# A change to a kernel

A Trainium2 kernel in Tile. Each change is traced through the code before it is run; then its result is given, and at the end why.

## The inputs

From the reference program:

~~~python
D_MODEL = 1024
BATCH = 1
SEQ = 1024
DEPTH = 1
PLE_DIM = 256
RMS_EPS = 1e-6
RET_HEADS = 8
RET_HEAD_DIM = 64
RET_WIDTH = RET_HEADS * RET_HEAD_DIM
RET_CHUNK = 128
RET_GN_EPS = 1e-5
ROPE_BASE = 10000.0
RWKV_HEADS = 8
RWKV_HEAD_DIM = 64
RWKV_WIDTH = RWKV_HEADS * RWKV_HEAD_DIM
DECAY_LORA = 64
AAA_LORA = 64
GATE_LORA = 128
RWKV_GN_EPS = 64e-5
L2_EPS = 1e-12
PEER_HEADS = 8
PEER_N_KEYS = 128
PEER_N_EXPERTS = PEER_N_KEYS * PEER_N_KEYS
PEER_QUERY_DIM = 256
PEER_HALF = PEER_QUERY_DIM // 2
PEER_TOPK = 16
PEER_TOKEN_BLOCK = 128
RET_SIZES = (RET_WIDTH, RET_WIDTH, RET_WIDTH, RET_WIDTH)
RWKV_SIZES = (RWKV_WIDTH, RWKV_WIDTH, RWKV_WIDTH, DECAY_LORA, AAA_LORA, GATE_LORA)
GATE_SIZES = (D_MODEL, D_MODEL)
RET_COLS = sum(RET_SIZES)
RWKV_COLS = sum(RWKV_SIZES)
GATE_COLS = sum(GATE_SIZES)
IN_COLS = RET_COLS + RWKV_COLS + GATE_COLS
kernel_name = 'hybrid_retention_rwkv7_peer_block'
~~~

The reference program's inputs, by name, type and shape:

~~~text
x: float32 [1, 1024, 1024]
p: float32 [1, 1, 1024, 256]
g_mix: float32 [1, 1024]
w_in: float32 [1, 1024, 5888]
ret_gn_g: float32 [1, 512]
rwkv_mu: float32 [1, 1792]
rwkv_w0: float32 [1, 512]
rwkv_w_up: float32 [1, 64, 512]
rwkv_a0: float32 [1, 512]
rwkv_a_up: float32 [1, 64, 512]
rwkv_g_up: float32 [1, 128, 512]
rwkv_k_k: float32 [1, 512]
rwkv_k_a: float32 [1, 512]
rwkv_r_k: float32 [1, 8, 64]
rwkv_gn_g: float32 [1, 512]
rwkv_gn_b: float32 [1, 512]
w_ret_br: float32 [1, 512, 1024]
w_rwkv_br: float32 [1, 512, 1024]
w_o: float32 [1, 1024, 1024]
g_ffn: float32 [1, 1024]
w_pq: float32 [1, 1024, 2048]
peer_sub_keys: float32 [1, 8, 2, 128, 128]
peer_u: float32 [1, 16384, 1024]
peer_v: float32 [1, 16384, 1024]
g_ple: float32 [1, 1024]
w_ple_gate: float32 [1, 1024, 1024]
w_ple_up: float32 [1, 256, 1024]
g_final: float32 [1024]
~~~

## The kernel

This version passes the check below. Parts that the changes do not touch are left out, as marked.

~~~python
import math
from contextlib import ExitStack
import numpy as np
import concourse.bass as bass
import concourse.tile as tile
from concourse import mybir
F32 = mybir.dt.float32
F16 = mybir.dt.float16
F32R = mybir.dt.float32r
BF16 = mybir.dt.bfloat16
I32 = mybir.dt.int32
U32 = mybir.dt.uint32
AF = mybir.ActivationFunctionType
ALU = mybir.AluOpType
AX = mybir.AxisListType
PSUM = bass.MemoryType.PSUM
P = 128
D = 1024
S = 1024
T = 256
NB = T // 128
NC = T // 64
NP = S // T
KAPPA = math.exp(-0.5)
LOWEST = -3.0e38
RET0, RWKV0, GATE0 = 0, 2048, 3840
def _blockdiag(b):
    z = np.zeros((128, 128), np.float32)
    z[:64, :64] = b
    z[64:, 64:] = b
    return z
def make_consts():
    parts, off = [], {}
    def add(name, a):
        off[name] = (sum(p.shape[1] for p in parts), a.shape[1])
        parts.append(np.ascontiguousarray(a, np.float32))
    i = np.arange(128)
    t = np.arange(64)
    one = np.ones((64, 64), np.float32)
    add("ident", np.eye(128))
    add("iota", np.tile(np.arange(128)[None], (128, 1)))
    persistent = sum(p.shape[1] for p in parts)
    gam = 1.0 - 2.0 ** (-5.0 - np.arange(8))
    add("rdec", np.repeat(gam ** 128, 64).reshape(4, 128).T)
    add("i2", np.vstack([np.eye(64)] * 2))
    add("bones", _blockdiag(one))
    add("hsel", np.repeat(np.eye(2), 64, 0))
    add("cent", _blockdiag(np.eye(64) - 1.0 / 64))
    add("scanm", np.tile((np.arange(256) % 64 != 0)[None], (128, 1)))
    def lvl(l):
        return ((t[:, None] // (2 * l) == t[None, :] // (2 * l))
                & (t[:, None] % (2 * l) >= l) & (t[None, :] % (2 * l) < l)).astype(np.float32)
    masks = sum(p.shape[1] for p in parts)
    add("causT", i[:, None] <= i[None, :])
    lt = (t[None, :] < t[:, None])
    add("mAM", np.vstack([np.hstack([one, lt])] * 2))
    le = (t[:, None] <= t[None, :])
    add("mBN", np.vstack([np.hstack([one, le])] * 2))
    add("mBase", np.vstack([np.hstack([one, one]), np.hstack([one, le])]))
    for l in (1, 2, 4, 8, 16, 32):
        add(f"lvl{l}", _blockdiag(lvl(l)))
# ... lines 62 to 69 left out
    rot = cs.transpose(0, 1, 3, 2, 4).reshape(S, 4 * 256).astype(f4)
    return np.concatenate(parts, 1), off, (persistent, masks), rot
VEC = [("g_mix", 8), ("g_ffn", 8), ("g_ple", 8), ("rwkv_mu", 14), ("rwkv_w0", 4), ("rwkv_a0", 4),
       ("rwkv_k_k", 4), ("rwkv_k_a", 4), ("rwkv_r_k", 4), ("rwkv_gn_g", 4), ("rwkv_gn_b", 4)]
VOFF = {}
# ... lines 75 to 78 left out
NVEC = _o
def bcast_rows(ap, n):
    return bass.AP(tensor=ap.tensor, offset=ap.offset, ap=[[0, P], [1, n]])
class Builder:
    def __init__(self, ctx, tc, ins, out, off, npers, dbg=None):
        self.ctx, self.tc, self.nc = ctx, tc, tc.nc
        self.i, self.out, self.off, (self.npers, self.nmask) = ins, out, off, npers
        self.dbg = dbg or {}
        self.uid = 0
        self.ph = "s"
    def nm(self, s):
        self.uid += 1
        return f"{self.ph}.{s}_{self.uid}"
    def dump(self, key, ap, dst_slice=None):
        if key in self.dbg:
            d = self.dbg[key]
            self.nc.sync.dma_start(d if dst_slice is None else dst_slice(d), ap)
    def setup(self):
        nc, tc = self.nc, self.tc
        self.q = nc.scalar if self.cfg["mq"] else nc.sync
        self.cp = self.ctx.enter_context(tc.tile_pool(name="cp", bufs=1))
        cp = self.cp
        self.cpers = cp.tile([P, self.npers], F32, name="cpers")
        self.q.dma_start(self.cpers, self.i["c_misc"][:, :self.npers])
        self.ident = self.cpers[:, 0:128]
        self.iota = self.cpers[:, 128:256]
        self.iota16 = cp.tile([P, 16], F16, name="iota16")
        nc.vector.tensor_copy(self.iota16, self.iota[:, 0:16])
        self.iota8 = cp.tile([P, 128, 8], BF16, name="iota8")
        nc.vector.tensor_copy(self.iota8, self.iota[:, :, None].to_broadcast([P, 128, 8]))
        self.vt = cp.tile([P, NVEC], F32, name="vt")
        self.rw_state = cp.tile([64, 4, 128], F32, name="rw_state")
        self.ret_state = cp.tile([P, 4, 128], F32, name="ret_state")
        nc.vector.memset(self.rw_state, 0.0)
        nc.vector.memset(self.ret_state, 0.0)
        self.omu = cp.tile([P, 14], F32, name="omu")
        self.zlast = cp.tile([P, 14], F32, name="zlast")
        nc.vector.memset(self.zlast, 0.0)
        self.oka = cp.tile([P, 4], F32, name="oka")
        self.x1d = tc.dram_tile([S, D], F32, name="x1d")
        self.h2d = tc.dram_tile([S, D], F32, name="h2d")
        self.idsd = tc.dram_tile([S, 128], I32, name="idsd")
        self.gated = tc.dram_tile([S, 128], F32, name="gated")
        self.wd = tc.dram_tile([S, 128], F32, name="wd")
        self.x2d = tc.dram_tile([S, D], F32, name="x2d")
# ... lines 124 to 128 left out
        self.skd = tc.dram_tile([P, 16, 128], F32, name="skd")
        self.ijd = tc.dram_tile([P, 2, S], F32, name="ijd")
    def v(self, name, k=0):
        c = VOFF[name] + k
        return self.vt[:, c:c + 1]
    def const(self, name):
        o, n = self.off[name]
        if o >= self.nmask:
            return self.cmask[:, o - self.nmask:o - self.nmask + n]
        return self.cmix[:, o - self.npers:o - self.npers + n]
    def open_mixers(self):
        nc, tc = self.nc, self.tc
        mctx = self.mctx = ExitStack()
        def pool(name, bufs, **kw):
            return mctx.enter_context(tc.tile_pool(name=name, bufs=bufs, **kw))
        self.mc = pool("mc", 1)
        self.wk = pool("wk", 2)
        self.ps = pool("psmm", 4, space=PSUM)
        self.pt = self.pf
        self.pb = (2, 2, 2)
        self.stm = 0
        ncols = self.i["c_misc"].shape[1]
        self.cmix = self.mc.tile([P, self.nmask - self.npers], F32, name="cmix")
        self.q.dma_start(self.cmix, self.i["c_misc"][:, self.npers:self.nmask])
        self.cmask = self.mc.tile([P, ncols - self.nmask], BF16, name="cmask")
# ... lines 154 to 172 left out
        for k in range(2):
            RB1 = mc.tile([P, NC, 256], F32, name=f"RB1_{k}")
            RB2 = mc.tile([P, NC, 256], F32, name=f"RB2_{k}")
            for t in (RB1, RB2):
                nc.gpsimd.memset(t[:, :, 0:128], 0.0)
                nc.vector.tensor_copy(t[:, :, 128:192], i2[:, None, :].to_broadcast([P, NC, 64]))
            self.opsets.append((RB1, RB2))
        skr = self.i["peer_sub_keys"][0].rearrange("h c k d -> k (h c) d")
        for q in range(4):
# ... lines 182 to 187 left out
            st = self.st([P, 4, 128], "M")
            nc.scalar.copy(st.rearrange("p a b -> p (a b)"), pt)
            self.q.dma_start(self.skd[:, q * 4:q * 4 + 4, :], st)
    def flat(self, name):
        ap = self.i[name]
        n = 1
        for s_ in ap.shape:
            n *= s_
        return bass.AP(tensor=ap.tensor, offset=ap.offset, ap=[[1, n]])
    def mm(self):
        return self.ps.tile([P, 512], F32, tag="mm", name=self.nm("mm"), bufs=self.pb[0])
    def pr(self):
        return self.ps.tile([P, 512], F32, tag=f"pr{self.stm}", name=self.nm("pr"), bufs=self.pb[1])
    def st(self, shape, tag, dtype=F32):
        return self.wk.tile(shape, dtype, tag=f"{tag}{self.stm}", name=self.nm(tag), bufs=1)
    def pf(self):
        return self.ps.tile([P, 512], F32, tag="pf", name=self.nm("pf"), bufs=self.pb[2])
    def weights(self, src):
        nc, wp = self.nc, self.wp
        kc, n = src.shape[0] // P, src.shape[1]
        size, braw, bhi = self.wcfg
        step = min(kc, size // n)
        out = []
        for k0 in range(0, kc, step):
            raw = wp.tile([P, size], F32, tag="raw", name=self.nm("raw"), bufs=braw)
            hi = wp.tile([P, size], F32R, tag="whi", name=self.nm("whi"), bufs=bhi)
            lo = wp.tile([P, size], F32R, tag="wlo", name=self.nm("wlo"), bufs=bhi)
            rv, hv, lv = (t[:, :step * n].rearrange("p (k n) -> p k n", k=step) for t in (raw, hi, lo))
            nc.sync.dma_start(rv, src[k0 * P:(k0 + step) * P, :].rearrange("(k p) n -> p k n", p=P))
            with self.tc.high_priority():
                nc.scalar.copy(hv, rv)
                nc.vector.tensor_sub(lv, rv, hv)
            out += [(hv[:, k], lv[:, k]) for k in range(step)]
        return out
    def plain(self, src):
        kc, n = src.shape[0] // P, src.shape[1]
        size, bufs = self.wcfg[:2]
        step = min(kc, size // n)
        out = []
        for k0 in range(0, kc, step):
            raw = self.wp.tile([P, size], F32, tag="raw", name=self.nm("raw"), bufs=bufs)
            rv = raw[:, :step * n].rearrange("p (k n) -> p k n", k=step)
            self.nc.sync.dma_start(rv, src[k0 * P:(k0 + step) * P, :].rearrange("(k p) n -> p k n", p=P))
            out += [rv[:, k] for k in range(step)]
        return out
    def mm4(self, out, terms):
        for j, (l, r) in enumerate(terms):
            self.nc.tensor.matmul(out, l, r, start=(j == 0), stop=(j == len(terms) - 1))
    def mm3(self, out, terms):
        n = len(terms)
        for j, (lh, ll, rh, rl) in enumerate(terms):
            self.nc.tensor.matmul(out, lh, rh, start=(j == 0), stop=False)
            self.nc.tensor.matmul(out, lh, rl, start=False, stop=False)
            self.nc.tensor.matmul(out, ll, rh, start=False, stop=(j == n - 1))
    def rstd(self, x, eps=1e-6, n=D):
        nc, pool = self.nc, self.npool
        junk = pool.tile([P, D], BF16, tag="stage", name=self.nm("junk"), bufs=3 if pool is self.h1 else 1)
        st = pool.tile([P, 2], F32, tag="st", name=self.nm("st"), bufs=4)
        nc.scalar.activation(junk, x, AF.Square, accum_out=st[:, 0:1])
        nc.vector.tensor_scalar(st[:, 0:1], st[:, 0:1], 1.0 / n, eps, op0=ALU.mult, op1=ALU.add)
        self.rsqrt(st[:, 1:2], st[:, 0:1], pool=pool)
        return st[:, 1:2]
    def rsqrt(self, y, x, wide=None, pool=None):
        V = self.nc.vector
        n = x.shape[-1]
        t = pool.tile([P, n], F32, tag=f"rsq{n}", name=self.nm("rsq"), bufs=2) if pool else self.st([P, n], f"rsq{n}")
        V.tensor_scalar(y.bitcast(I32), x.bitcast(I32), -0.5, 1597463007.0, op0=ALU.mult, op1=ALU.add)
        for step in range(3):
            V.tensor_mul(t, x, y)
            V.scalar_tensor_tensor(t, t, -0.5, y, op0=ALU.mult, op1=ALU.mult)
            if wide is None or step < 2:
                V.scalar_tensor_tensor(y, t, 1.5, y, op0=ALU.add, op1=ALU.mult)
            else:
                sh = list(wide.shape)
                V.scalar_tensor_tensor(wide, t[:, :, None].to_broadcast(sh), 1.5, y[:, :, None].to_broadcast(sh),
                                       op0=ALU.add, op1=ALU.mult)
    def to_T(self, xs, gname, hi, lo):
        nc = self.nc
        for kc in range(8):
            pt = self.mm()[:, :T]
            for tb in range(NB):
                nc.tensor.transpose(pt[:, tb * 128:(tb + 1) * 128], xs[tb][:, kc * 128:(kc + 1) * 128], self.ident)
            g = self.v(gname, kc)
            nc.scalar.activation(hi[:, kc, :], pt, AF.Copy, scale=g)
            nc.vector.scalar_tensor_tensor(lo[:, kc, :], pt, g, hi[:, kc, :], op0=ALU.mult, op1=ALU.subtract)
    def project(self, t0, n):
        self.ph = f"P{t0}"
        nc, h1 = self.nc, self.h1
        self.t0, self.n = t0, n
        self.chunk = n if n <= 512 else n // 2
        hT = [h1.tile([P, 8, n], F32R, tag=f"hT{k}", name=self.nm("hT")) for k in range(2)]
        self.rgn = h1.tile([P, 512], F32, tag="rgn", name=self.nm("rgn"))
        self.q.dma_start(self.rgn, bcast_rows(self.flat("ret_gn_g"), 512))
        self.lora = h1.tile([P, 512], F32, tag="lora", name=self.nm("lora"))
        self.q.dma_start(self.lora[0:64], self.i["rwkv_w_up"][0])
        self.q.dma_start(self.lora[64:128], self.i["rwkv_a_up"][0])
        self.gup = h1.tile([P, 512], F32, tag="gup", name=self.nm("gup"))
        self.q.dma_start(self.gup, self.i["rwkv_g_up"][0])
        for b2 in range(n // T):
            xs = []
            for tb in range(NB):
                self.stm = tb
                x = self.st([P, D], "FQ")
                r0 = t0 + b2 * T + tb * 128
                self.q.dma_start(x, self.i["x"][0, r0:r0 + 128, :])
                r = self.rstd(x)
# ... lines 294 to 297 left out
    def columns(self, w):
        for c0 in range(0, self.n, self.chunk):
            tt = slice(c0, c0 + self.chunk)
            pz = self.mm()[:, :self.chunk]
            self.mm3(pz, [(*w[kc], self.hT[0][:, kc, tt], self.hT[1][:, kc, tt]) for kc in range(8)])
            yield slice(self.t0 + c0, self.t0 + c0 + self.chunk), pz
    def stage(self, bufs=3):
        return self.h1.tile([P, 512], F32, tag="stage", name=self.nm("stage"), bufs=bufs)
    def project_rwkv(self):
        self.ph = f"Pw{self.t0}"
# ... lines 308 to 340 left out
    def project_gates(self, cts):
        self.ph = f"Pg{self.t0}"
        nc = self.nc
        w_in = self.i["w_in"][0]
        for ct in cts:
            w = self.weights(w_in[:, GATE0 + ct * 128:GATE0 + ct * 128 + 128])
            for tt, pz in self.columns(w):
                o = self.stage()[:, :self.chunk]
                nc.scalar.activation(o, pz, AF.Sigmoid)
                self.q.dma_start(self.gd[ct % 8, :, ct // 8, tt], o)
    def project_ret(self, cts):
        self.ph = f"Pr{self.t0}"
        nc, wk, hT = self.nc, self.wk, self.hT
        w_in = self.i["w_in"][0]
        for ct in cts:
            w = self.weights(w_in[:, ct * 256:ct * 256 + 256])
            cs = slice(ct * 256, ct * 256 + 256)
            for tb in range(self.n // 128):
# ... lines 359 to 363 left out
                if ct < 4:
                    rt = self.h1.tile([P, 2, 128], F32, tag="rot", name=self.nm("rot"), bufs=2)
# ... lines 366 to 382 left out
    def retention(self, hf):
        self.ph = f"T{hf}"
        nc = self.nc
        R = self.ret_state
        for tb in range(NB):
# ... lines 388 to 453 left out
    def rwkv(self, hf):
        for p in range(4):
            self.rwkv_pair(hf, p)
    def rwkv_pair(self, hf, p):
        self.ph = f"R{hf}{p}"
# ... lines 459 to 461 left out
        V = nc.vector
        tt = slice(hf * T, hf * T + T)
        def wT(tag):
            return self.st([P, T], tag)
        def c3(ap):
            return ap.rearrange("p (c t) -> p c t", c=NC)
        def load(j, tag):
            t = wT(tag)
            self.q.dma_start(t, self.zsd[j, p, :, tt])
            return t
        zr, zk, zv, cs, a = (load(j, t) for j, t in enumerate(("zr", "zkk", "zvv", "cs", "aa")))
        V.tensor_tensor_scan(cs, self.const("scanm"), cs, 0.0, op0=ALU.mult, op1=ALU.add)
        E = self.st([P, NC, 65], "E")
# ... lines 475 to 490 left out
        k2 = wT("t1")
# ... lines 492 to 500 left out
        ST = self.st([P, NC + 1, 2, 64], "ST")
# ... lines 502 to 510 left out
        PC = self.st([64, 2, NC], "PC")
        nc.scalar.copy(PC.rearrange("p h c -> p (h c)"), pc[0:64, :2 * NC])
        FQ = self.rwkv_group(self.opsets[p % 2])
# ... lines 514 to 526 left out
        Y = wT("t1")
        nc.scalar.copy(Y, pY)
        self.dump("orwkv", Y, lambda d: d[p * 128:p * 128 + 128, tt])
        po = self.pr()[:, :T]
        nc.tensor.matmul(po, self.const("cent"), Y, start=True, stop=True)
        oc = wT("t2")
        nc.scalar.copy(oc, po)
        sq = wT("t1")
        nc.scalar.activation(sq, po, AF.Square)
# ... lines 536 to 538 left out
        V.tensor_mul(oc, oc, load(5, "zkk"))
        self.dump("yrwkv", oc, lambda d: d[p * 128:p * 128 + 128, tt])
        self.q.dma_start(self.yd[:, 4 + p, tt], oc)
    def head_rsqrt(self, sq, op, guard, scale=1.0):
        nc = self.nc
        pn = self.pr()
        for tb in range(NB):
# ... lines 546 to 552 left out
        for tb in range(NB):
# ... lines 554 to 557 left out
    def rwkv_group(self, ops):
        nc = self.nc
        RB1, RB2 = ops
        V = nc.vector
        def g4(tag):
            return self.st([P, NC, 128], tag)
        def bc(m, n):
            return m[:, None, :].to_broadcast([P, n, 128])
        def j4(t):
            return t.rearrange("p (j n) -> p j n", j=NC)
        M, LT, AM, BN = g4("M"), g4("LT"), g4("AM"), g4("BN")
        for half in range(2):
            p1, p2 = self.pr(), self.pr()
            sl = slice(half * 2, half * 2 + 2)
            for j in range(2):
                c = half * 2 + j
                nc.tensor.matmul(p1[:, j * 256:j * 256 + 256], RB2[:, c, 0:128], RB1[:, c, :], start=True, stop=True)
                nc.tensor.matmul(p2[:, j * 256:j * 256 + 256], RB1[:, c, 0:128], RB2[:, c, :], start=True, stop=True)
# ... lines 576 to 579 left out
            V.tensor_mul(BN[:, sl], q2[:, :, 128:256], bc(self.const("mBN"), 2))
            nc.scalar.copy(LT[:, sl], q2[:, :, 0:128])
        V.tensor_add(M, M, bc(self.ident, NC))
        for l in (2, 4, 8, 16, 32):
            X = g4("X")
# ... lines 585 to 587 left out
            MT = g4("MT")
            pt = self.pr()
            for j in range(NC):
                nc.tensor.transpose(pt[:, j * 128:j * 128 + 128], M[:, j], self.ident)
            nc.scalar.copy(MT.rearrange("p j n -> p (j n)"), pt)
            V.tensor_mul(X, j4(px), bc(self.const(f"lvl{l}"), NC))
            pm = self.pr()
# ... lines 595 to 600 left out
        Z = BN
        nc.scalar.copy(Z.rearrange("p j n -> p (j n)"), pz)
        FQ = self.st([P, 2, NC, 128], "FQ")
        r = [slice(0, 64), slice(64, 128)]
        for h in range(2):
            pb = self.pr()
# ... lines 607 to 612 left out
    def branches(self, u):
        self.ph = f"M{u}"
        nc, big = self.nc, self.big
        t0, n = self.cfg["mf"][u]
        yT = big.tile([P, 8, n], F32, tag="yT", name=self.nm("yT"))
        self.q.dma_start(yT, self.yd[:, :, t0:t0 + n])
        mT = big.tile([P, 8, n], F32, tag="mT", name=self.nm("mT"))
        wr, ww = self.i["w_ret_br"][0], self.i["w_rwkv_br"][0]
        for dt in range(8):
            dc = slice(dt * 128, dt * 128 + 128)
            sg = big.tile([P, 2, n], F32, tag="sg", name=self.nm("sg"), bufs=2)
            self.q.dma_start(sg, self.gd[dt, :, :, t0:t0 + n])
            w = self.plain(wr[:, dc]) + self.plain(ww[:, dc])
            for b in range(2):
# ... lines 627 to 631 left out
    def w_out(self, u, mT):
        self.ph = f"O{u}"
        nc, big = self.nc, self.big
        t0, n = self.cfg["mf"][u]
        wo = self.i["w_o"][0]
        xs = []
        for tb in range(n // 128):
            x = big.tile([P, D], F32, tag=f"x1_{tb}", name=self.nm("x1"))
            self.q.dma_start(x, self.i["x"][0, t0 + tb * 128:t0 + tb * 128 + 128, :])
            xs.append(x)
        for ct in range(4):
            cs = slice(ct * 256, ct * 256 + 256)
            w = self.plain(wo[:, cs])
            for tb in range(n // 128):
                tt = slice(tb * 128, tb * 128 + 128)
                po = self.mm()[:, :256]
                self.mm4(po, [(mT[:, kc, tt], w[kc]) for kc in range(8)])
                nc.vector.tensor_add(xs[tb][:, cs], xs[tb][:, cs], po)
        for tb in range(n // 128):
            self.dump("x1", xs[tb], lambda d: d[t0 + tb * 128:t0 + tb * 128 + 128, :])
        return xs
    def norm2(self, u, xs):
        self.ph = f"N{u}"
        nc, big = self.nc, self.big
        V = nc.vector
        t0, n = self.cfg["mf"][u]
        hT = big.tile([P, 8, n], F32, tag="h2T" if n <= T else "yT", name=self.nm("h2T"))
        for tb in range(n // 128):
            rows = slice(t0 + tb * 128, t0 + tb * 128 + 128)
            self.q.dma_start(self.x1d[rows, :], xs[tb])
            r = self.rstd(xs[tb])
            h2 = big.tile([P, D], F32, tag="row", name=self.nm("h2"))
# ... lines 664 to 673 left out
    def queries(self, u, hT):
        self.ph = f"F{u}"
        nc, big = self.nc, self.big
        t0, n = self.cfg["mf"][u]
        w_pq = self.i["w_pq"][0]
        for h in range(8):
            sk = big.tile([P, 2, 128], F32, tag="sk", name=self.nm("sk"), bufs=2)
            self.q.dma_start(sk, self.skd[:, 2 * h:2 * h + 2, :])
            qs = []
            for c in range(2):
# ... lines 684 to 687 left out
                qT = big.tile([P, n], F32, tag="qT", name=self.nm("qT"), bufs=3 if n <= T else 2)
                nc.scalar.copy(qT, pq)
                qs.append(qT)
            for b in range(0, n // 128, 2):
# ... lines 692 to 696 left out
                sc = big.tile([P, 2, 2, 128], F32, tag="sc", name=self.nm("sc"), bufs=2)
                nc.scalar.copy(sc, pS)
                b0 = t0 // 128 + b
                self.q.dma_start(self.scd[b0:b0 + 2, :, h].rearrange("b p c n -> p b c n"), sc)
    def choose(self, b):
        self.ph = f"S{b}"
        tv = self.sel.tile([P, 8, 2, 16], F32, tag="tv", name=self.nm("tv"), bufs=1)
        ti = self.sel.tile([P, 8, 2, 16], U32, tag="ti", name=self.nm("ti"), bufs=1)
        for h in range(0, 8, 2):
            sc = self.sel.tile([P, 2, 2, 128], F32, tag="oh", name=self.nm("sc"), bufs=2)
            self.q.dma_start(sc, self.scd[b, :, h:h + 2])
            for k in range(2):
                for c in range(2):
                    self.top16(tv[:, h + k, c, :], ti[:, h + k, c, :], sc[:, k, c, :])
        self.select(b, tv, ti)
    def top16(self, v, i, s):
        V = self.nc.vector
        V.max(v[:, 0:8], s)
        V.max_index(i[:, 0:8], v[:, 0:8], s)
        V.match_replace(s, v[:, 0:8], s, LOWEST)
        V.max(v[:, 8:16], s)
        V.max_index(i[:, 8:16], v[:, 8:16], s)
    BOXES = [(0, 1, 16), (1, 3, 8), (4, 4, 4), (8, 8, 1)]
    cfg = dict(nv=5, parts=((0, 256), (256, 768)), mq=0, vq=1, wp1=(512, 4, 4), mf=((0, 256), (256, 256), (512, 512)), wp2=(1024, 4, 0), nu=3,
               order="[0 w R0 r T0 g ] { M0 O0 N0 F0 } [1 w S0 S1 R1 r T1 R2 D0 g T2 D1 ] "
                     "{ M1 O1 N1 F1 | R3 T3 M2 S2 O2 N2 S3 F2 }",
               later=("D2 S4 D3 S5", "D4 D5 S6 S7", "G6 G7", ""), dense=3)
    def select(self, b, tv, ti):
        self.ph = f"S{b}"
        nc, wk = self.nc, self.sel
        V = nc.vector
        def t(tag, dt, shape=(8, 16)):
            return wk.tile([P, *shape], dt, tag=tag, name=self.nm(tag), bufs=2 if tag == "oh" else 1)
        cand = t("oh", F32, (8, 64))
        o = 0
        for i0, ni, nj in self.BOXES:
            sh = [P, 8, ni, nj]
            V.tensor_add(cand[:, :, o:o + ni * nj].rearrange("p h (i j) -> p h i j", i=ni),
                         tv[:, :, 0, i0:i0 + ni, None].to_broadcast(sh), tv[:, :, 1, None, 0:nj].to_broadcast(sh))
            o += ni * nj
        tih = t("tih", F16, (8, 2, 16))
        V.tensor_copy(tih, ti)
# ... lines 739 to 743 left out
        V.tensor_scalar(m, bp, 3, None, op0=ALU.logical_shift_right)
        V.tensor_scalar(n, bp, 2, None, op0=ALU.logical_shift_right)
# ... lines 746 to 752 left out
        V.scalar_tensor_tensor(m, n, 15.0, m, op0=ALU.add, op1=ALU.add)
        V.tensor_tensor(m, bp, m, op=ALU.bitwise_and)
        V.tensor_copy(rank[:, 1], m)
        ijf = t("ijf", F32, (2, 8, 16))
        sh = [P, 4, 16, 16]
        i16 = self.iota16[:, None, None, :].to_broadcast(sh)
        for c in range(2):
            for hh in (slice(0, 4), slice(4, 8)):
                oh = t("oh", F32, (8, 64)).rearrange("p a b -> p (a b)").bitcast(F16)
                oh = oh.rearrange("p (h k n) -> p h k n", h=4, k=16)
                V.tensor_tensor(oh, rank[:, c, hh, :, None].to_broadcast(sh), i16, op=ALU.is_equal)
                V.tensor_mul(oh, oh, tih[:, hh, c, None, :].to_broadcast(sh))
                for w in (8, 4, 2):
                    V.tensor_add(oh[:, :, :, 0:w], oh[:, :, :, 0:w], oh[:, :, :, w:2 * w])
                V.tensor_add(ijf[:, c, hh, :], oh[:, :, :, 0], oh[:, :, :, 1])
        ijf = ijf.rearrange("p c h k -> p c (h k)")
        gt, s8 = t("gt", F32), t("s8", F32, (2, 8))
        V.tensor_sub(gt, bv, bv[:, :, 0:1].to_broadcast([P, 8, 16]))
        nc.scalar.activation(gt, gt, AF.Exp)
        V.tensor_reduce(s8[:, 0], gt, axis=AX.X, op=ALU.add)
        V.reciprocal(s8[:, 1], s8[:, 0])
        V.tensor_mul(gt, gt, s8[:, 1, :, None].to_broadcast([P, 8, 16]))
        ids = t("ids", I32, (128,))
        V.scalar_tensor_tensor(ids, ijf[:, 0], 128.0, ijf[:, 1], op0=ALU.mult, op1=ALU.add)
        pt = self.pt()[:, :256]
        for j in range(2):
            nc.tensor.transpose(pt[:, j * 128:j * 128 + 128], ijf[:, j, :], self.ident)
        ijT = t("ijT", F32, (2, 128))
        nc.scalar.copy(ijT.rearrange("p a b -> p (a b)"), pt)
        rows = slice(b * 128, b * 128 + 128)
        self.q.dma_start(self.idsd[rows, :], ids)
        self.q.dma_start(self.gated[rows, :], gt.rearrange("p h k -> p (h k)"))
        self.q.dma_start(self.ijd[:, :, rows], ijT)
        self.dump("ids", ids, lambda d: d[rows, :])
        self.dump("gates", gt.rearrange("p h k -> p (h k)"), lambda d: d[rows, :])
    def open_dots(self, n):
        up = ExitStack()
        self.up = up.enter_context(self.tc.tile_pool(name=self.nm("up"), bufs=1, side="right"))
        self.nu = n
        return up
    def dots(self, b, direct=False):
        self.ph = f"D{b}"
        nc, up = self.nc, self.up
        V = nc.vector
        rows = slice(b * 128, b * 128 + 128)
        def t128(tag, dt=F32, bufs=1):
            return up.tile([P, 128], dt, tag=tag, name=self.nm(tag), bufs=bufs)
        ids, gt = t128("u_ids", I32), t128("u_gt")
        self.q.dma_start(ids, self.idsd[rows, :])
        self.q.dma_start(gt, self.gated[rows, :])
        h2 = up.tile([P, D], F32, tag="u_h2", name=self.nm("u_h2"), bufs=1)
        self.q.dma_start(h2, self.h2d[rows, :])
        act = t128("u_act")
        table = self.i["peer_u"][0]
        for k in range(128):
            u = up.tile([P, D], F32, tag="u", name=self.nm("u"), bufs=self.nu)
            nc.gpsimd.indirect_dma_start(out=u, out_offset=None, in_=table,
                                         in_offset=bass.IndirectOffsetOnAxis(ap=ids[:, k:k + 1], axis=0))
            V.scalar_tensor_tensor(u, u, 1.0, h2, op0=ALU.mult, op1=ALU.mult, accum_out=act[:, k:k + 1])
        self.dump("act", act, lambda d: d[rows, :])
        t = t128("u_t", bufs=1)
        nc.scalar.activation(t, act, AF.Square)
        V.tensor_scalar(t, t, 0.044715, 1.0, op0=ALU.mult, op1=ALU.add)
        V.tensor_mul(t, t, act)
        nc.scalar.activation(t, t, AF.Tanh, scale=math.sqrt(2.0 / math.pi))
        V.scalar_tensor_tensor(t, t, 1.0, act, op0=ALU.add, op1=ALU.mult)
        V.scalar_tensor_tensor(t, t, 0.5, gt, op0=ALU.mult, op1=ALU.mult)
        self.dump("w", t, lambda d: d[rows, :])
        if not direct:
            self.q.dma_start(self.wd[rows, :], t)
            return
        self.ph = f"G{b}"
        table = self.i["peer_v"][0]
        x = up.tile([P, D], F32, tag="u_h2", name=self.nm("u_x"), bufs=1)
        self.q.dma_start(x, self.x1d[rows, :])
        for k in range(128):
            u = up.tile([P, D], F32, tag="u", name=self.nm("v"), bufs=self.nu)
            nc.gpsimd.indirect_dma_start(out=u, out_offset=None, in_=table,
                                         in_offset=bass.IndirectOffsetOnAxis(ap=ids[:, k:k + 1], axis=0))
            V.scalar_tensor_tensor(x, u, t[:, k:k + 1], x, op0=ALU.mult, op1=ALU.add)
        self.q.dma_start(self.x2d[rows, :], x)
        self.dump("x2", x, lambda d: d[rows, :])
    def open_values(self):
        vc = ExitStack()
        e = vc.enter_context
        self.wl = e(self.tc.tile_pool(name="wl", bufs=1))
        self.vp = e(self.tc.tile_pool(name="vp", bufs=2))
        self.pacc = e(self.tc.tile_pool(name="pacc", bufs=4, space=PSUM))
        self.pw = e(self.tc.tile_pool(name="pw", bufs=3, space=PSUM))
        self.pt = lambda: self.pw.tile([P, 512], F32, tag="pw", name=self.nm("pt"))
        return vc
    def keys(self, q):
        self.ph = f"W{q}"
        nc, vp = self.nc, self.vp
        V = nc.vector
        t0 = q * 256
        ijf = vp.tile([P, 2, 256], F32, tag="x", name=self.nm("ijf"), bufs=1)
        self.q.dma_start(ijf, self.ijd[:, :, t0:t0 + 256])
        ij = vp.tile([P, 2, 256], BF16, tag="ij", name=self.nm("ij"))
        V.tensor_copy(ij, ijf)
        w3 = vp.tile([P, 3, 256], BF16, tag="w3", name=self.nm("w3"))
        pt = self.pw.tile([P, 512], F32, tag="pw", name=self.nm("pwT"))
        for tb in range(2):
            w = vp.tile([P, 128], F32, tag="w", name=self.nm("w"))
            self.q.dma_start(w, self.wd[t0 + tb * 128:t0 + tb * 128 + 128, :])
            nc.tensor.transpose(pt[:, tb * 128:tb * 128 + 128], w, self.ident)
        rest = vp.tile([P, 256], F32, tag="rest", name=self.nm("rest"), bufs=1)
        nc.scalar.copy(rest, pt[:, :256])
        for k in range(3):
            V.tensor_copy(w3[:, k], rest)
            if k < 2:
                V.tensor_sub(rest, rest, w3[:, k])
        return ij, w3
    def build(self, q, half, kw):
        self.ph = f"W{q}"
        nc, vp = self.nc, self.vp
        V = nc.vector
        ij, w3 = kw
        W = self.wl.tile([P, 64, 256], F32, tag=f"W{half}", name=self.nm("W"))
        for t8 in range(0, 256, 8):
            A = vp.tile([P, 128, 8], BF16, tag="A", name=self.nm("A"))
            B = vp.tile([P, 3, 64, 8], BF16, tag="B", name=self.nm("B"))
            one = vp.tile([P, 64, 8], BF16, tag="one", name=self.nm("one"), bufs=1)
            pw = self.pw.tile([P, 512], F32, tag="pw", name=self.nm("pw"))
            tt = slice(t8, t8 + 8)
            V.tensor_tensor(A, self.iota8, ij[:, None, 0, tt].to_broadcast([P, 128, 8]), op=ALU.is_equal)
            V.tensor_tensor(one, self.iota8[:, half * 64:half * 64 + 64],
                            ij[:, None, 1, tt].to_broadcast([P, 64, 8]), op=ALU.is_equal)
            for k in range(3):
                V.tensor_mul(B[:, k], one, w3[:, None, k, tt].to_broadcast([P, 64, 8]))
            for t in range(8):
                for k in range(3):
                    nc.tensor.matmul(pw[:, t * 64:t * 64 + 64], A[:, :, t], B[:, k, :, t], start=(k == 0), stop=(k == 2))
            nc.scalar.copy(W[:, :, tt].rearrange("p j t -> p t j"), pw.rearrange("p (t j) -> p t j", t=8))
        return W
    def stream(self, q, half, W, acc):
        self.ph = f"V{q}"
        nc, vp = self.nc, self.vp
        table = self.i["peer_v"][0].rearrange("(a b) d -> a b d", b=128)
        for jj in range(64):
            j = half * 64 + jj
            v = vp.tile([P, D], F32, tag="v", name=self.nm("v"), bufs=self.cfg["nv"])
            nc.sync.dma_start(v, table[:, j, :])
            for tb in range(2):
                for n in range(2):
                    nc.tensor.matmul(acc[tb][n], W[:, jj, tb * 128:tb * 128 + 128], v[:, n * 512:n * 512 + 512],
                                     start=(j == 0), stop=(j == 127))
    def values(self):
        V, nc, vp = self.nc.vector, self.nc, self.vp
        self.q = nc.scalar if self.cfg["vq"] else nc.sync
        kw = self.keys(0)
        W = [self.build(0, h, kw) for h in range(2)]
        nq = self.cfg["dense"]
        for q in range(nq):
            for step in self.cfg["later"][q].split():
                if step[0] == "S":
                    self.choose(int(step[1:]))
                else:
                    self.dots(int(step[1:]), step[0] == "G")
            acc = [[self.pacc.tile([P, 512], F32, tag="acc", name=self.nm("acc")) for _ in range(2)] for _ in range(2)]
            self.stream(q, 0, W[0], acc)
            if q < nq - 1:
                kw = self.keys(q + 1)
                W[0] = self.build(q + 1, 0, kw)
            self.stream(q, 1, W[1], acc)
            if q < nq - 1:
                W[1] = self.build(q + 1, 1, kw)
            self.ph = f"V{q}"
            for tb in range(2):
                rows = slice(q * 256 + tb * 128, q * 256 + tb * 128 + 128)
                for n in range(2):
                    cols = slice(n * 512, n * 512 + 512)
                    x = vp.tile([P, 512], F32, tag="x", name=self.nm("x"), bufs=1)
                    self.q.dma_start(x, self.x1d[rows, cols])
                    V.tensor_add(x, x, acc[tb][n])
                    self.q.dma_start(self.x2d[rows, cols], x)
                    self.dump("x2", x, lambda d: d[rows, cols])
    def open_tail(self):
        c = ExitStack()
        e = c.enter_context
        self.open_weights(c, "wp3", 1024, 3, 3)
        self.big = e(self.tc.tile_pool(name="tbig", bufs=2))
        self.npool = self.wk = e(self.tc.tile_pool(name="twk", bufs=2))
        self.ps = e(self.tc.tile_pool(name="tps", bufs=4, space=PSUM))
        self.pb = (8, 0, 0)
        self.gfin = self.wk.tile([P, D], F32, tag="gfin", name="gfin", bufs=1)
        self.q.dma_start(self.gfin, bcast_rows(self.flat("g_final"), D))
        return c
    def tail(self, hf):
        self.ph = f"L{hf}"
        nc, big, wk = self.nc, self.big, self.wk
        V = nc.vector
        t0 = hf * T
        wg, wu = self.i["w_ple_gate"][0], self.i["w_ple_up"][0]
        hT = [big.tile([P, 8, T], F32R, tag=f"hT{k}", name=self.nm("h3T")) for k in range(2)]
        pT = [big.tile([P, 2, T], F32R, tag=f"pT{k}", name=self.nm("pT")) for k in range(2)]
        x2s, xn, pps = [], [], []
        for tb in range(NB):
            rows = slice(t0 + tb * 128, t0 + tb * 128 + 128)
            x = wk.tile([P, D], F32, tag="x2", name=self.nm("x2"), bufs=4)
            self.q.dma_start(x, self.x2d[rows, :])
            r = self.rstd(x)
            n = wk.tile([P, D], F32, tag="xn", name=self.nm("xn"), bufs=4)
            V.tensor_scalar(n, x, r, None, op0=ALU.mult)
            pp = wk.tile([P, 256], F32, tag="pp", name=self.nm("pp"), bufs=4)
# ... lines 958 to 962 left out
        for kc in range(2):
            pt = self.mm()[:, :T]
            for tb in range(NB):
                nc.tensor.transpose(pt[:, tb * 128:tb * 128 + 128], pps[tb][:, kc * 128:kc * 128 + 128], self.ident)
            nc.scalar.copy(pT[0][:, kc, :], pt)
            V.tensor_sub(pT[1][:, kc, :], pt, pT[0][:, kc, :])
        for ct in range(4):
            cs = slice(ct * 256, ct * 256 + 256)
            w, wq = self.weights(wg[:, cs]), self.weights(wu[:, cs])
            for tb in range(NB):
                tt = slice(tb * 128, tb * 128 + 128)
                po = self.mm()[:, :256]
                self.mm3(po, [(hT[0][:, kc, tt], hT[1][:, kc, tt], *w[kc]) for kc in range(8)])
                pu = self.mm()[:, :256]
                self.mm3(pu, [(pT[0][:, kc, tt], pT[1][:, kc, tt], *wq[kc]) for kc in range(2)])
                sg = wk.tile([P, 256], F32, tag="sg", name=self.nm("sg"))
                nc.scalar.activation(sg, po, AF.Sigmoid)
                V.tensor_mul(sg, sg, pu)
                V.tensor_add(x2s[tb][:, cs], x2s[tb][:, cs], sg)
        for tb in range(NB):
            rows = slice(t0 + tb * 128, t0 + tb * 128 + 128)
            r = self.rstd(x2s[tb])
            o = wk.tile([P, D], F32, tag="o", name=self.nm("o"))
            V.scalar_tensor_tensor(o, x2s[tb], r, self.gfin, op0=ALU.mult, op1=ALU.mult)
            self.q.dma_start(self.out[0, rows, :], o)
    def open_weights(self, ctx, name, size, raw, hi, side="left"):
        self.wcfg = (size, raw, hi)
        self.wp = ctx.enter_context(self.tc.tile_pool(name=name, bufs=2, side=side))
    def open_part(self):
        h1 = ExitStack()
        self.npool = self.h1 = h1.enter_context(self.tc.tile_pool(name=self.nm("h1"), bufs=1, side="right"))
        self.open_weights(h1, self.nm("wp1"), *self.cfg["wp1"], "right")
        return h1
    def open_big(self):
        bg = ExitStack()
        self.npool = self.big = bg.enter_context(self.tc.tile_pool(name=self.nm("big"), bufs=1, side="right"))
        return bg
    def mixers(self):
        up = self.open_dots(self.cfg["nu"])
        self.sel = up.enter_context(self.tc.tile_pool(name="sel", bufs=1, side="right"))
        self.open_mixers()
        mT, xs, h2T = {}, {}, {}
        for step in self.cfg["order"].split():
            op, k = step[0], int(step[1:] or 0)
            if op == "[":
                pools = self.open_part()
                self.project(*self.cfg["parts"][k])
            elif op in "{|":
                if op == "{":
                    outer = ExitStack()
                    self.open_weights(outer, self.nm("wp2"), *self.cfg["wp2"], "right")
                else:
                    pools.close()
                pools = self.open_big()
# ... lines 1017 to 1038 left out
            elif op == "S":
                self.choose(k)
            else:
                self.dots(k)
        self.mctx.close()
        return up
    def run(self):
        self.setup()
        up = self.mixers()
        vc = self.open_values()
        self.values()
        vc.close()
        tl = self.open_tail()
        for hf in range(NP):
            self.tail(hf)
        tl.close()
        up.close()
_INS = ["x", "p", "g_mix", "w_in", "ret_gn_g", "rwkv_mu", "rwkv_w0", "rwkv_w_up", "rwkv_a0", "rwkv_a_up", "rwkv_g_up",
        "rwkv_k_k", "rwkv_k_a", "rwkv_r_k", "rwkv_gn_g", "rwkv_gn_b", "w_ret_br", "w_rwkv_br", "w_o", "g_ffn", "w_pq",
        "peer_sub_keys", "peer_u", "peer_v", "g_ple", "w_ple_gate", "w_ple_up", "g_final"]
def kernel(**inputs):
# ... lines 1060 to 1066 left out
    for name, a in given.items():
        arrays[f"in_{name}_dram"] = a
        ins[name] = nc.dram_tensor(f"in_{name}_dram", a.shape, mybir.dt.from_np(a.dtype), kind="ExternalInput").ap()
    out = nc.dram_tensor("out_0_dram", (1, S, D), F32, kind="ExternalOutput").ap()
# ... lines 1071 to 1076 left out
~~~

## The check

Each version is built for the chip and then run in the instruction-level simulator with its race detector on. The run must end, and the outputs must be finite and agree with the reference within bounds. A version can fail by a data race, a semaphore race, a deadlock, NaN or inf, wrong values, a read of memory that it has not written, or a refusal by the build. The simulator fills memory that was never written with NaN and refuses most reads of bytes that still belong to an earlier tile. Tile gives a tile its slot at its first write; tiles of one tag take their slots in the order in which the code first writes them, while other ready work may be reordered; a deadlock over slots is found when the kernel is built. The race detector takes semaphore waits and drains, with what follows from them, as order. Queue order serves between TensorE's matmuls and transposes, except in the row-tile case below; on another engine it does not order a compute instruction's write after an earlier compute instruction's read, whatever the distance. It also counts as data races, when nothing orders them, two engines on one PSUM bank and 32-partition quadrant, reads included; two matmuls from different row tiles of one tiling mode into one bank and quadrant; and two Pool instructions in which different Q7 cores both read or both write the same 16 partitions, the cores being counted from each operand's start partition. A wait on an engine's compute instruction covers its earlier compute instructions. Most reads of SBUF or PSUM bytes last written under another tensor's name are refused, padding included.

## Change 1, to the kernel above

~~~diff
--- before.py
+++ after.py
@@ -104,8 +104,9 @@
         self.iota = self.cpers[:, 128:256]
         self.iota16 = cp.tile([P, 16], F16, name="iota16")
         nc.vector.tensor_copy(self.iota16, self.iota[:, 0:16])
-        self.iota8 = cp.tile([P, 128, 8], BF16, name="iota8")
-        nc.vector.tensor_copy(self.iota8, self.iota[:, :, None].to_broadcast([P, 128, 8]))
+        G = self.cfg["group"]
+        self.iotag = cp.tile([P, 128, G], BF16, name="iotag")
+        nc.vector.tensor_copy(self.iotag, self.iota[:, :, None].to_broadcast([P, 128, G]))
         self.vt = cp.tile([P, NVEC], F32, name="vt")
         self.rw_state = cp.tile([64, 4, 128], F32, name="rw_state")
         self.ret_state = cp.tile([P, 4, 128], F32, name="ret_state")
@@ -717,10 +718,11 @@
         V.max(v[:, 8:16], s)
         V.max_index(i[:, 8:16], v[:, 8:16], s)
     BOXES = [(0, 1, 16), (1, 3, 8), (4, 4, 4), (8, 8, 1)]
-    cfg = dict(nv=5, parts=((0, 256), (256, 768)), mq=0, vq=1, wp1=(512, 4, 4), mf=((0, 256), (256, 256), (512, 512)), wp2=(1024, 4, 0), nu=3,
+    cfg = dict(nv=5, parts=((0, 256), (256, 768)), mq=0, vq=1, wp1=(512, 4, 4), mf=((0, 256), (256, 256), (512, 256), (768, 256)), wp2=(1024, 4, 0), nu=3,
+               group=16, nab=3, units=((0, 384), (384, 384)), ju=((0, 32), (32, 32), (64, 32), (96, 32)),
                order="[0 w R0 r T0 g ] { M0 O0 N0 F0 } [1 w S0 S1 R1 r T1 R2 D0 g T2 D1 ] "
-                     "{ M1 O1 N1 F1 | R3 T3 M2 S2 O2 N2 S3 F2 }",
-               later=("D2 S4 D3 S5", "D4 D5 S6 S7", "G6 G7", ""), dense=3)
+                     "{ M1 O1 N1 F1 R3 T3 M2 O2 N2 S2 F2 M3 O3 N3 S3 F3 } D2",
+               later=("D3 S4 D4 S5 D5", "S6 G6 S7 G7"))
     def select(self, b, tv, ti):
         self.ph = f"S{b}"
         nc, wk = self.nc, self.sel
@@ -835,91 +837,102 @@
     def open_values(self):
         vc = ExitStack()
         e = vc.enter_context
-        self.wl = e(self.tc.tile_pool(name="wl", bufs=1))
+        self.wl = e(self.tc.tile_pool(name="wl", bufs=2))
         self.vp = e(self.tc.tile_pool(name="vp", bufs=2))
-        self.pacc = e(self.tc.tile_pool(name="pacc", bufs=4, space=PSUM))
-        self.pw = e(self.tc.tile_pool(name="pw", bufs=3, space=PSUM))
+        self.pacc = e(self.tc.tile_pool(name="pacc", bufs=6, space=PSUM))
+        self.pw = e(self.tc.tile_pool(name="pw", bufs=2, space=PSUM))
         self.pt = lambda: self.pw.tile([P, 512], F32, tag="pw", name=self.nm("pt"))
         return vc
-    def keys(self, q):
-        self.ph = f"W{q}"
+    def keys(self, u):
+        self.ph = f"W{u}"
         nc, vp = self.nc, self.vp
         V = nc.vector
-        t0 = q * 256
-        ijf = vp.tile([P, 2, 256], F32, tag="x", name=self.nm("ijf"), bufs=1)
-        self.q.dma_start(ijf, self.ijd[:, :, t0:t0 + 256])
-        ij = vp.tile([P, 2, 256], BF16, tag="ij", name=self.nm("ij"))
+        t0, n = self.cfg["units"][u]
+        ijf = vp.tile([P, 2, n], F32, tag="x", name=self.nm("ijf"), bufs=1)
+        self.q.dma_start(ijf, self.ijd[:, :, t0:t0 + n])
+        ij = vp.tile([P, 2, n], BF16, tag="ij", name=self.nm("ij"))
         V.tensor_copy(ij, ijf)
-        w3 = vp.tile([P, 3, 256], BF16, tag="w3", name=self.nm("w3"))
+        w3 = vp.tile([P, 3, n], BF16, tag="w3", name=self.nm("w3"))
         pt = self.pw.tile([P, 512], F32, tag="pw", name=self.nm("pwT"))
-        for tb in range(2):
+        for tb in range(n // 128):
             w = vp.tile([P, 128], F32, tag="w", name=self.nm("w"))
             self.q.dma_start(w, self.wd[t0 + tb * 128:t0 + tb * 128 + 128, :])
             nc.tensor.transpose(pt[:, tb * 128:tb * 128 + 128], w, self.ident)
-        rest = vp.tile([P, 256], F32, tag="rest", name=self.nm("rest"), bufs=1)
-        nc.scalar.copy(rest, pt[:, :256])
+        rest = vp.tile([P, n], F32, tag="rest", name=self.nm("rest"), bufs=1)
+        nc.scalar.copy(rest, pt[:, :n])
         for k in range(3):
             V.tensor_copy(w3[:, k], rest)
             if k < 2:
                 V.tensor_sub(rest, rest, w3[:, k])
         return ij, w3
-    def build(self, q, half, kw):
-        self.ph = f"W{q}"
+    def build(self, u, k, kw):
+        self.ph = f"W{u}"
         nc, vp = self.nc, self.vp
         V = nc.vector
         ij, w3 = kw
-        W = self.wl.tile([P, 64, 256], F32, tag=f"W{half}", name=self.nm("W"))
-        for t8 in range(0, 256, 8):
-            A = vp.tile([P, 128, 8], BF16, tag="A", name=self.nm("A"))
-            B = vp.tile([P, 3, 64, 8], BF16, tag="B", name=self.nm("B"))
-            one = vp.tile([P, 64, 8], BF16, tag="one", name=self.nm("one"), bufs=1)
+        n = self.cfg["units"][u][1]
+        j0, nj = self.cfg["ju"][k]
+        W = self.wl.tile([P, nj, n], F32, tag="W", name=self.nm("W"))
+        G = self.cfg["group"]
+        for g0 in range(0, n, G):
+            A = vp.tile([P, 128, G], BF16, tag="A", name=self.nm("A"), bufs=self.cfg["nab"])
+            B = vp.tile([P, 3, nj, G], BF16, tag="B", name=self.nm("B"), bufs=self.cfg["nab"])
+            one = vp.tile([P, nj, G], BF16, tag="one", name=self.nm("one"))
             pw = self.pw.tile([P, 512], F32, tag="pw", name=self.nm("pw"))
-            tt = slice(t8, t8 + 8)
-            V.tensor_tensor(A, self.iota8, ij[:, None, 0, tt].to_broadcast([P, 128, 8]), op=ALU.is_equal)
-            V.tensor_tensor(one, self.iota8[:, half * 64:half * 64 + 64],
-                            ij[:, None, 1, tt].to_broadcast([P, 64, 8]), op=ALU.is_equal)
-            for k in range(3):
-                V.tensor_mul(B[:, k], one, w3[:, None, k, tt].to_broadcast([P, 64, 8]))
-            for t in range(8):
+            tt = slice(g0, g0 + G)
+            V.tensor_tensor(A, self.iotag, ij[:, None, 0, tt].to_broadcast([P, 128, G]), op=ALU.is_equal)
+            V.tensor_tensor(one, self.iotag[:, j0:j0 + nj],
+                            ij[:, None, 1, tt].to_broadcast([P, nj, G]), op=ALU.is_equal)
+            V.tensor_mul(B, one[:, None].to_broadcast([P, 3, nj, G]),
+                         w3[:, :, None, tt].to_broadcast([P, 3, nj, G]))
+            for t in range(G):
                 for k in range(3):
-                    nc.tensor.matmul(pw[:, t * 64:t * 64 + 64], A[:, :, t], B[:, k, :, t], start=(k == 0), stop=(k == 2))
-            nc.scalar.copy(W[:, :, tt].rearrange("p j t -> p t j"), pw.rearrange("p (t j) -> p t j", t=8))
+                    nc.tensor.matmul(pw[:, t * nj:t * nj + nj], A[:, :, t], B[:, k, :, t], start=(k == 0), stop=(k == 2))
+            nc.scalar.copy(W[:, :, tt].rearrange("p j t -> p t j"), pw[:, :G * nj].rearrange("p (t j) -> p t j", t=G))
         return W
-    def stream(self, q, half, W, acc):
-        self.ph = f"V{q}"
+    def stream(self, u, k, W, acc):
+        self.ph = f"V{u}"
         nc, vp = self.nc, self.vp
         table = self.i["peer_v"][0].rearrange("(a b) d -> a b d", b=128)
-        for jj in range(64):
-            j = half * 64 + jj
+        j0, nj = self.cfg["ju"][k]
+        for jj in range(nj):
+            j = j0 + jj
             v = vp.tile([P, D], F32, tag="v", name=self.nm("v"), bufs=self.cfg["nv"])
             nc.sync.dma_start(v, table[:, j, :])
-            for tb in range(2):
-                for n in range(2):
-                    nc.tensor.matmul(acc[tb][n], W[:, jj, tb * 128:tb * 128 + 128], v[:, n * 512:n * 512 + 512],
+            for tb in range(len(acc)):
+                for h in range(2):
+                    nc.tensor.matmul(acc[tb][h], W[:, jj, tb * 128:tb * 128 + 128], v[:, h * 512:h * 512 + 512],
                                      start=(j == 0), stop=(j == 127))
+    def later(self, steps):
+        for step in steps.split():
+            if step[0] == "S":
+                self.choose(int(step[1:]))
+            else:
+                self.dots(int(step[1:]), step[0] == "G")
     def values(self):
         V, nc, vp = self.nc.vector, self.nc, self.vp
         self.q = nc.scalar if self.cfg["vq"] else nc.sync
-        kw = self.keys(0)
-        W = [self.build(0, h, kw) for h in range(2)]
-        nq = self.cfg["dense"]
-        for q in range(nq):
-            for step in self.cfg["later"][q].split():
-                if step[0] == "S":
-                    self.choose(int(step[1:]))
-                else:
-                    self.dots(int(step[1:]), step[0] == "G")
-            acc = [[self.pacc.tile([P, 512], F32, tag="acc", name=self.nm("acc")) for _ in range(2)] for _ in range(2)]
-            self.stream(q, 0, W[0], acc)
-            if q < nq - 1:
-                kw = self.keys(q + 1)
-                W[0] = self.build(q + 1, 0, kw)
-            self.stream(q, 1, W[1], acc)
-            if q < nq - 1:
-                W[1] = self.build(q + 1, 1, kw)
-            self.ph = f"V{q}"
-            for tb in range(2):
-                rows = slice(q * 256 + tb * 128, q * 256 + tb * 128 + 128)
+        units, nk = self.cfg["units"], len(self.cfg["ju"])
+        work = [(u, k) for u in range(len(units)) for k in range(nk)]
+        kw, W = {0: self.keys(0)}, {}
+        for i in range(2):
+            W[i] = self.build(*work[i], kw[0])
+        for i, (u, k) in enumerate(work):
+            if k == 0:
+                self.later(self.cfg["later"][u])
+                acc = [[self.pacc.tile([P, 512], F32, tag="acc", name=self.nm("acc")) for _ in range(2)]
+                       for _ in range(units[u][1] // 128)]
+            self.stream(u, k, W.pop(i), acc)
+            if i + 2 < len(work):
+                u2, k2 = work[i + 2]
+                if u2 not in kw:
+                    kw[u2] = self.keys(u2)
+                W[i + 2] = self.build(u2, k2, kw[u2])
+            if k < nk - 1:
+                continue
+            self.ph = f"V{u}"
+            for tb in range(units[u][1] // 128):
+                rows = slice(units[u][0] + tb * 128, units[u][0] + tb * 128 + 128)
                 for n in range(2):
                     cols = slice(n * 512, n * 512 + 512)
                     x = vp.tile([P, 512], F32, tag="x", name=self.nm("x"), bufs=1)
~~~

### Trace

1. The diff, hunk by hunk.
- `setup`: `iota8` [P,128,8] becomes `iotag` [P,128,16] bf16, pool `cp`.
- `cfg`: `mf` gets four units of 256. New keys are `group=16`, `nab=3`, `units` (0,384),(384,384) and `ju` (four ranges of 32). `order` drops `|`, puts R3 T3 and M2..F3 inside one `{ }` and adds `D2` after it. `later` has two entries.
- `open_values`: `wl` bufs 2, `pacc` 4→6 banks, `pw` 3→2 banks.
- `keys`: n=384; tags `x`, `ij`, `w3`, `rest` grow; three transposes into `pt`.
- `build`: one tag `W` [P,32,384]; A, B with 3 slots; `one` 2 slots; one 4-D multiply.
- `stream`: 32 values of j per call, 3×2 accumulators.
- `later`, `values`: work list of 8 items, builds two ahead.

2. PSUM banks in the values phase. `pacc` holds tag `acc` with 6 slots and `pw` holds tag `pw` with 2, each [P,512] fp32, one bank. 6+2 = 8. The Trainium skill, PSUM — Partial Sum Buffer, gives 8 banks per partition. `self.mctx.close()` releases `psmm` before `open_values`; `up` and `sel` are SBUF. `self.pt` also draws tag `pw`. It fits with no bank spare.

3. Are the DRAM rows written before they are read? `keys(0)` reads `ijd` 0:384 (S0, S1, S2) and `wd` rows 0:384 (D0, D1, D2). All six are in `order`; D2 follows `}` and needs S2 and `h2d` rows 256:384 from N1, both earlier. S2, S3 need `scd` blocks 2, 3, written by F1 (`b0 = 256 // 128 = 2`). F2 writes blocks 4, 5 and F3 writes 6, 7. M2 reads `yd` 512:768 (R2, T2); M3 reads 768:1024 (R3, T3 come first). `keys(1)` is called at i=2, since `work[4] = (1, 0)`. It reads `ijd` 384:768 (S3, S4, S5) and `wd` (D3, D4, D5), all traced by `later[0]` at i=0. `x2d` rows 0:768 come from the two units, 768:1024 from G6, G7 after S6, S7. Every row has its writer ahead of its reader.

4. Slots of tag `W`, 2 slots. W0→slot a, W1→slot b. At i=0 `stream` reads W0, then `build` writes W2, which needs a; its release depends on stream 0's matmuls, traced earlier on TensorE. At i=3, W5 waits for stream 3. At i=5, W7 is the last build; i=6, 7 build nothing. Could a waiting W2 block stream 1? Build 2 fills both `pw` banks with groups 0 and 1, and its ScalarE copies wait only for stream 0. Stream 0 needs `v`, `acc` and W0, none of them `pw`. `later[0]` takes `pw` for S4, S5 transposes after build 1 and frees it by the `ijT` copy. The chain has no cycle.

5. Slots of `acc`. Unit 0 writes six tiles at j=0 (`start=(j == 0)`) and stops at j=127, reached at k=3, jj=31: 96+31 = 127. Unit 1's six tiles are first written at i=4 and need unit 0's slots, freed by `V.tensor_add(x, x, acc[tb][n])` traced at i=3. Those adds need tag `x` (1 slot), first written by `ijf` of `keys(1)` at i=2, freed by `V.tensor_copy(ij, ijf)`, which depends on S5 only. Each `acc` is its own bank, so no two groups share written-bits. Tags `ij` and `w3` have 2 slots for two units.

6. The build matmuls. `pw[:, t*32:t*32+32]` for t=0..15 covers columns 0..511. Each t runs k=0,1,2 in TensorE order and finishes before the next `start` clears the bank's bits; data stays. The copy reads `pw[:, :512]`, all written. The loop variable `k` shadows the argument, but `j0, nj` were taken before. 384/16 = 24 groups write all of W. `B[p,k,j,t] = one[p,j,t] * w3[p,k,t]`: `w3[:, :, None, tt]` is [P,3,1,16], broadcast along j; three free dims, SBUF, partition 0. `iotag[:, j0:j0+32]` holds the values j0.., matching `table[:, j, :]` in `stream`. In `keys`, `pt[:, :384]` is written by three transposes before `rest` reads it. The arithmetic agrees.

7. SBUF, values phase, bytes per partition.
- `wl`: before 2×65536 = 131072; now 2×32×384×4 = 98304.
- `vp` now: x 3072, ij 3072, w3 4608, w 1024, rest 1536, A 3×4096 = 12288, B 3×3072 = 9216, one 2048, v 20480: 57344. Before: 2048+2048+3072+1024+1024+4096+6144+1024+20480 = 40960.
- `cp`: +2048.
Net: −32768+16384+2048 = −14336. The phase shrinks.

8. SBUF, mixer phase. Here `cp` grows by 2048 with nothing given back in the `[ ]` parts. Resident printed tags:
- `cp`: cpers 1024, iotag 4096, two states 4096, small tiles about 450: about 9700.
- `up`: ids, gt, act, t 2048; h2 4096; u 12288: 18432.
- `sel`: tv, ti 2048, oh 4096, tih 512, ijf 1024, gt 512, ids 512, ijT 1024, s8 64: about 9800, plus left-out tags.
- - `mc`: RB1, RB2 ×2 = 16384; cmix 582 columns = 2328; cmask about 2560.
- `wk`: per stream FQ 4096, M, LT, AM, BN, X, MT 12288, seven [P,256] tags 7168, E 1040, ST 2560, PC: about 27200; two streams 54400.
- part [1, n=768: hT 2×24576 = 49152, rgn, lora, gup 6144, stage 6144, rot 2048: 63488; `wp1` raw, whi, wlo 4×2048 each = 24576.
Sum: about 201,700 bytes, against the roughly 208 KiB (212,992) usable that the Trainium skill, SBUF — State Buffer, states. The tags of `retention`, `project_rwkv`, `select` and `open_mixers` are left out, so the total cannot be completed. The visible margin is about 11 KB, and padding plus the unseen tags come out of it; 2048 more bytes may or may not fit.

9. The second `{ }` block. Without `|` one `big` pool serves units 1..3, all n=256, the same tags and sizes as unit 0: yT, mT, h2T 8192 each, x1 8192, sg 4096, row 4096, qT 3072, sc 4096, sk 2048, stage 2048: about 52 KB plus `wp2` 16 KB, below the 88 KB of part [1. Single-slot tags: yT(2) waits for M1's matmuls; x1_tb(2) for N1; h2T(2) for F1; all traced earlier. S2 sits between N2 and F2 and uses `sel` and `pf` only. The handling of `}` is left out; `dots` uses `up` alone, still open.

10. Weighing. No read lacks a writer, no slot cycle appears, and PSUM fits exactly. The riskiest access is the ScalarE write into a reused `W` slot, closed by the slot's release, which depends on the matmuls of `self.stream(u, k, W.pop(i), acc)`. The open risk is the extra 2048 bytes of `iotag` during part [1, where the printed lines show no overflow. The forecast is a pass, with a refusal for space as the next most likely outcome.

Verdict before the run: it passes the check (chance of passing: 62 in 100).

### Result

The version passed the check.

## Why change 1 passed

A near version produced NaN or inf:

~~~text
NonfiniteError: wd_79 has 16384 nan elements, 100%
~~~

From that version to this one:

~~~diff
--- before.py
+++ after.py
@@ -720,8 +720,8 @@
     BOXES = [(0, 1, 16), (1, 3, 8), (4, 4, 4), (8, 8, 1)]
     cfg = dict(nv=5, parts=((0, 256), (256, 768)), mq=0, vq=1, wp1=(512, 4, 4), mf=((0, 256), (256, 256), (512, 256), (768, 256)), wp2=(1024, 4, 0), nu=3,
-               group=16, units=((0, 384), (384, 384), (768, 256)), ju=((0, 32), (32, 32), (64, 32), (96, 32)),
+               group=16, nab=3, units=((0, 384), (384, 384)), ju=((0, 32), (32, 32), (64, 32), (96, 32)),
                order="[0 w R0 r T0 g ] { M0 O0 N0 F0 } [1 w S0 S1 R1 r T1 R2 D0 g T2 D1 ] "
                      "{ M1 O1 N1 F1 R3 T3 M2 O2 N2 S2 F2 M3 O3 N3 S3 F3 } D2",
-               later=("D3 S4 S5", "D4 D5 S6 S7", "D6 D7"))
+               later=("D3 S4 D4 S5 D5", "S6 G6 S7 G7"))
     def select(self, b, tv, ti):
         self.ph = f"S{b}"
@@ -876,6 +876,6 @@
         G = self.cfg["group"]
         for g0 in range(0, n, G):
-            A = vp.tile([P, 128, G], BF16, tag="A", name=self.nm("A"))
-            B = vp.tile([P, 3, nj, G], BF16, tag="B", name=self.nm("B"))
+            A = vp.tile([P, 128, G], BF16, tag="A", name=self.nm("A"), bufs=self.cfg["nab"])
+            B = vp.tile([P, 3, nj, G], BF16, tag="B", name=self.nm("B"), bufs=self.cfg["nab"])
             one = vp.tile([P, nj, G], BF16, tag="one", name=self.nm("one"))
             pw = self.pw.tile([P, 512], F32, tag="pw", name=self.nm("pw"))
~~~

The weakest place is the order between `keys(u)` and the `dots` steps that write `wd`. In `values`, `keys(u2)` is traced two work items ahead: at i=2, `work[4] = (1, 0)`, so `keys(1)` loads `self.wd[t0 + tb * 128:...]` for rows 384:768 before `later[1]` runs at i=4. The rule comes from the code, together with the way Tile builds dependencies from the access history: a load is ordered after a write only if that write was traced earlier. So D3, D4 and D5 must all be traced no later than `later[0]`, and `later=("D3 S4 D4 S5 D5", ...)` puts them there, each after its S step.

The near version had `"D3 S4 S5"` first and `"D4 D5 S6 S7"` second. There `keys(1)` read `wd` rows 512:640 and 640:768 before D4 and D5 were traced. Its third unit had the same fault: `keys(2)` at i=6 read rows 768:1024 before `"D6 D7"` at i=8; this version drops that unit and covers those rows with G6 and G7. The message names `wd` with 16384 NaN elements, 100%, which is one 128×128 block never written; it is likely the D4 block, the first such load. On a chip that order would likely feed stale memory into `W` (not run).

The kernel before the change was protected the same way: `"D2 S4 D3 S5"` preceded `keys(1)`, which reads `wd` rows 256:512, and `"D4 D5 S6 S7"` preceded `keys(2)`, which reads rows 512:768.

The trace in hindsight. The forecast was right. Step 3 decided it: it placed `keys(1)` at i=2 and found D3, D4, D5 in `later[0]`, the line the near version lacked. The byte counts and bank counts of the trace are right. Step 5 is inexact twice, without harm to its conclusion: tag `x` is first written by `ijf` of `keys(0)`, and the `ijf` load of `keys(1)` depends on S3, S4 and S5, not on S5 only. Step 10 named the reused `W` slot as the riskiest access; the near run shows that the `wd` load of `keys(1)` was the fragile one. Step 8 rested on left-out tags of `retention`, `project_rwkv`, `select` and `open_mixers`, and step 9 on the left-out handling of `}`. The pass settles both doubts: the 2048 extra bytes of `iotag` fit, and the single `big` pool builds. It also confirms that 6+2 PSUM banks were accepted.

To carry over. When a change regroups a software-pipelined loop whose stages pass data through DRAM tiles, find the trip at which the prefetching stage is traced and check that every row it loads has its writer traced before that stage.
